# A change to a kernel

A Trainium2 kernel in Tile for eight cores. Each change is traced through the code before it is run; then its result is given, and at the end why.

## The inputs

From the reference program:

~~~python
D_MODEL = 1024
BATCH = 1
SEQ = 512
DEPTH = 1
N_HEADS_A = 8
HEAD_DIM_A = 64
N_IDX_HEADS = 16
IDX_DIM = 64
TOPK_MAX = 256
N_HEADS_B = 8
QK_NOPE_DIM = 64
QK_ROPE_DIM = 32
V_DIM_B = 64
Q_LORA = 384
KV_LORA = 256
D_MIX = N_HEADS_A * HEAD_DIM_A + N_HEADS_B * V_DIM_B
D_FF = 2816
ROPE_THETA = 10000.0
EPS = 1e-6
Q_BLOCK = 128
PROJ_SIZES = (
    N_HEADS_A * HEAD_DIM_A,
    HEAD_DIM_A,
    HEAD_DIM_A,
    N_IDX_HEADS * IDX_DIM,
    IDX_DIM,
    N_IDX_HEADS,
    Q_LORA,
    KV_LORA,
    QK_ROPE_DIM,
)
D_PROJ = sum(PROJ_SIZES)
kernel_name = "hybrid_dsa_mla_macaron"
_drawn_inputs = setup_float32
def setup_float32(seed: int = 0) -> dict:
    key = jax.random.key(0)
    ks = jax.random.split(key, 20)
    def w(k, shape, fan_in):
        return jax.random.normal(k, shape, jnp.float32) * (fan_in ** -0.5)
    def gain(k, shape):
        return 1.0 + 0.1 * jax.random.normal(k, shape, jnp.float32)
    L = DEPTH
    return {
        "x": jax.random.normal(ks[0], (BATCH, SEQ, D_MODEL), jnp.float32),
        "g_ffn1": gain(ks[1], (L, D_MODEL)),
        "w1_gate": w(ks[2], (L, D_MODEL, D_FF), D_MODEL),
        "w1_up": w(ks[3], (L, D_MODEL, D_FF), D_MODEL),
        "w1_down": w(ks[4], (L, D_FF, D_MODEL), D_FF),
        "g_mix": gain(ks[5], (L, D_MODEL)),
        "w_in": w(ks[6], (L, D_MODEL, D_PROJ), D_MODEL),
        "g_q_lat": gain(ks[7], (L, Q_LORA)),
        "g_kv_lat": gain(ks[8], (L, KV_LORA)),
        "w_uq": w(ks[9], (L, Q_LORA, N_HEADS_B * (QK_NOPE_DIM + QK_ROPE_DIM)), Q_LORA),
        "w_ukv": w(ks[10], (L, KV_LORA, N_HEADS_B * (QK_NOPE_DIM + V_DIM_B)), KV_LORA),
        "w_out": w(ks[11], (L, D_MIX, D_MODEL), D_MIX),
        "g_ffn2": gain(ks[12], (L, D_MODEL)),
        "w2_gate": w(ks[13], (L, D_MODEL, D_FF), D_MODEL),
        "w2_up": w(ks[14], (L, D_MODEL, D_FF), D_MODEL),
        "w2_down": w(ks[15], (L, D_FF, D_MODEL), D_FF),
        "g_final": gain(ks[16], (D_MODEL,)),
    }
def setup_float32(seed=0):
    import zlib
    import numpy as np
    out = dict(_drawn_inputs(seed))
    spreads = {}
    factors = {'g_q_lat': 5.571, 'g_kv_lat': 3.918, 'g_ffn2': 3.705}
    for name, (base, spread) in spreads.items():
        noise = np.random.default_rng([zlib.crc32(name.encode()), seed]).standard_normal(out[name].shape)
        drawn = base * np.exp(spread * noise) if base else spread * noise
        out[name] = __import__('jax').numpy.asarray(drawn.astype(out[name].dtype))
    for name, factor in factors.items():
        out[name] = (out[name] * factor).astype(out[name].dtype)
    return out
def setup_inputs():
    return {k: jnp.asarray(v).astype(jnp.bfloat16) for k, v in setup_float32(0).items()}
~~~

## The kernel

This version passes the check below. Parts that the changes do not touch are left out, as marked.

~~~python
import numpy as np
import concourse.bass as bass
from concourse import mybir
F32 = mybir.dt.float32
F16 = mybir.dt.float16
BF16 = mybir.dt.bfloat16
ALU = mybir.AluOpType
ACTF = mybir.ActivationFunctionType
AX = mybir.AxisListType
NEG = -1.0e30
EPS = 1e-6
ALLC = ("core_a", "core_b", "hbm")
def input_shard_spec():
    return {
        "w1_gate": (None, None, ALLC),
        "w1_up": (None, None, ALLC),
        "w1_down": (None, ALLC, None),
    }
def _np_bf16():
    import ml_dtypes
    return ml_dtypes.bfloat16
def _rope_np(dim):
    pos = np.arange(512, dtype=np.float32)
    inv = (10000.0 ** (-np.arange(0, dim, 2, dtype=np.float32) / dim)).astype(np.float32)
    ang = pos[:, None] * inv[None, :]
    return np.cos(ang), np.sin(ang)
def _tables():
    c64, s64 = _rope_np(64)
    c32, s32 = _rope_np(32)
# ... lines 30 to 46 left out
def kernel(tc, ins, outs):
    nc = tc.nc
    PE, DVE, ACT, POOL, SP = nc.tensor, nc.vector, nc.scalar, nc.gpsimd, nc.sync
    GR = [list(range(8))]
# ... lines 51 to 64 left out
    gsel_d = nc.inline_tensor(np.repeat(np.eye(2), 64, axis=1).astype(_np_bf16()), name="gsel")
    pid = SP.partition_id()
    from contextlib import ExitStack
    with ExitStack() as es:
        big = es.enter_context(tc.sbuf_pool(name="big", bufs=1))
        sb = es.enter_context(tc.sbuf_pool(name="sb", bufs=1))
# ... lines 71 to 75 left out
        KB = S0 + 25088
        def bt(shape, dt, off, name, bufs=1):
            return big.tile(shape, dt, name=name, offset=off, bufs=bufs)
        WO = S0 + 8704
        XD = D0 + 45056
        w2g = [bt([128, 2, 8, 352], BF16, G0 + c * 11264, f"w2g{c}") for c in range(4)]
# ... lines 82 to 84 left out
        wb = bt([128, 8, 752], BF16, D0 + 17408, "wb")
        wkq = bt([128, 8, 1152], BF16, D0 + 17408 + 12032, "wkq")
        wkv = wkq[:, :, 0:128]
        wqi = wkq[:, :, 128:1152]
        wqa = bt([128, 8, 512], BF16, D0 + 17408 + 30464, "wqa")
        wuq = bt([128, 3, 768], BF16, S0, "wuq")
        wukv = bt([128, 2, 1024], BF16, S0 + 4608, "wukv")
# ... lines 92 to 96 left out
        ysb = bt([128, 4, 1024], BF16, U0 + 27648, "ysb")
        recv = bt([128, 4, 1024], BF16, U0 + 35840, "recv")
        def rsqrt(dst, src, p0=0, p1=128):
            n = src.free_size()
            return POOL.tensor_tensor(dst, src, mhalf[p0:p1, 0:n], ALU.pow)
        loads = []
        def dep(a, b, sync=True):
            kind = mybir.DependencyClass.Sync if sync else mybir.DependencyClass.NoSync
            tc.add_manual_dep(a.ins, b.ins.name, mybir.DependencyInfo(kind, mybir.DependencyReason.DATA), reason="order")
        queue = []
        def ld(out, in_, depth=4, after=None, small=False):
            ins_ = SP.dma_start(out=out, in_=in_)
            if after is not None:
                dep(ins_, after)
            if queue:
                dep(ins_, queue[-1], False)
            queue.append(ins_)
            if not small:
                if len(loads) >= depth:
                    dep(ins_, loads[-depth])
                loads.append(ins_)
            return ins_
        def P(shape=(128, 512), dt=F32, tag="mm", bufs=5, name="pm"):
            return ps.tile(list(shape), dt, tag=tag, bufs=bufs, name=name)
        c16t = sb.tile([128, 256], F16, name="c16t")
        cbt = sb.tile([128, 384], BF16, name="cbt")
        ext = sb.tile([128, 8, 8, 16], BF16, name="ext")
        extf = ext[:].rearrange("p i h a -> p (i h a)")
        p2t = sb.tile([128, 128], F32, name="p2t")
        tab = sb.tile([128, 160], F16, name="tab")
        mask = sb.tile([128, 768], BF16, name="mask")
        xo = sb.tile([128, 512], BF16, name="xo")
        g1r = sb.tile([8, 128], BF16, name="g1r")
        gmix = sb.tile([128, 512], BF16, name="gmix")
        gf2 = sb.tile([128, 512], BF16, name="gf2")
        gfin = sb.tile([128, 512], BF16, name="gfin")
        gq = sb.tile([64, 384], BF16, name="gq")
        gkv = sb.tile([128, 256], BF16, name="gkv")
        w_first = []
        def warm(n, after=None, wz=extf, sync=True, d_=None, tag="sc"):
            if d_ is None:
                d_ = ps.tile([128, 512], F32, tag=tag, bufs={"sc": 1, "tp": 2, "mm": 5}[tag], name="dummy")
            m_ = None
            for i_ in range(n):
                m_ = PE.matmul(d_[:], lhsT=wz[:, 0:128], rhs=wz[:, 0:512], start=True, stop=True)
                if i_ == 0:
                    w_first.append(m_)
                if after is not None and i_ == 0:
                    dep(m_, after, sync)
            return m_
        mhalf = sb.tile([128, 4], F32, name="mhalf")
        POOL.memset(mhalf[:, 0:1], -0.5)
        POOL.memset(mhalf[:, 1:2], -1.0)
        identF = c16t[:, 0:128]
        pair16 = c16t[:, 128:256]
        identB = cbt[:, 0:128]
        x_in = ins["x"][0]
        zero = bt([128, 512], BF16, G0, "zero")
# ... lines 155 to 160 left out
        ld(g1r[:], ins["g_ffn1"][0].rearrange("(k p) -> k p", p=128), small=True)
        def ld_w1(w, nm):
            for q in range(2):
                ld(w[:, 4 * q:4 * q + 4, :], ins[nm][0].rearrange("(k p) f -> p k f", p=128)[:, 4 * q:4 * q + 4, :], depth=99)
# ... lines 165 to 174 left out
        gsel = sb.tile([2, 128], BF16, name="gsel")
        ld(gsel[:], gsel_d[:, :], small=True)
        grow = bt([2, 3, 512], BF16, S0 + 25088 - 3072, "grow")
        for gi, gn in enumerate(("g_mix", "g_ffn2", "g_final")):
# ... lines 179 to 188 left out
        w2g_v = ins["w2_gate"][0].rearrange("(k p) (h c f) -> c h p k f", p=128, h=2, c=4)
        w2u_v = ins["w2_up"][0].rearrange("(k p) (h c f) -> c h p k f", p=128, h=2, c=4)
        w2d_v = ins["w2_down"][0].rearrange("(h j p) d -> h p j d", p=128, h=2)
        def ld2(t, v, c, after=None):
            for h in range(2):
                for q in range(2):
                    ld(t[:, h, 4 * q:4 * q + 4, :], v[c, h][:, 4 * q:4 * q + 4, :], after=after)
                    after = None
        g1T = sb.tile([128, 8], F32, name="g1T")
        g1rb = sb.tile([8, 128], F16, name="g1rb")
        DVE.tensor_copy(g1rb[:], g1r[:])
        g1p = P((128, 8), F16, tag="tp", bufs=2, name="g1p")
        PE.transpose(g1p[:], g1rb[:], c16t[0:8, 0:8])
        DVE.tensor_copy(g1T[:], g1p[:])
        junk = sb.tile([128, 1024], BF16, name="junk")
        junk2 = bt([128, 1024], BF16, WO + 2048, "junk2")
        warm(8, None, zero)
        dgs = []
        warm_z = zero
        pows = []
        evs = []
        def prep(b):
            ms = sb.tile([128, 1], F32, name="ms", bufs=4)
            rs1 = sb.tile([128, 1], F32, name="rs1", bufs=4)
            msb = sb.tile([128, 1], F32, name="msb", bufs=4)
            sq_ = ACT.activation(junk[:, 0:512], xt[:, b, 0:512], ACTF.Square, scale=1.0 / 32.0, accum_out=ms[:])
            ttr_ = DVE.tensor_tensor_reduce(junk2[:, 0:512], xt[:, b, 512:1024], xt[:, b, 512:1024], 1.0 / 1024.0, EPS, ALU.mult, ALU.add, msb[:])
            if b > 1:
                dep(ttr_, evs[1][0], False)
                dep(sq_, evs[1][1], False)
            DVE.tensor_tensor(ms[:], ms[:], msb[:], ALU.add)
            pows.append(rsqrt(rs1[:], ms[:]))
            dgx = bt([128, 128], F16, WO + 4096, "dgx", bufs=4)
            dgs.append(DVE.tensor_scalar(dgx[:], identF, rs1[:], None, ALU.mult))
            for q in range(2):
                tpx = P((128, 4, 128), name="tpx")
                for k in range(4):
                    mt_ = PE.matmul(tpx[:, k, :], lhsT=xt[:, b, 512 * q + 128 * k:512 * q + 128 * k + 128], rhs=dgx[:], start=True, stop=True)
                if q == 0:
                    e0 = DVE.tensor_tensor(hT[:, 0:4, 128 * b:128 * b + 128], tpx[:],
                                      g1T[:, 0:4].unsqueeze(2).to_broadcast([128, 4, 128]), ALU.mult)
                else:
                    for k in range(4):
                        e1 = ACT.activation(hT[:, 4 + k, 128 * b:128 * b + 128], tpx[:, k, :], ACTF.Copy, scale=g1T[:, 4 + k:5 + k])
            evs.append((e0, e1))
            if b < 2:
                warm(3, mt_, zero, False)
        prep(0)
        prep(1)
        DVE.tensor_copy(p2t[:], pair16)
        fsz = [128, 128, 96]
        pgs = {}
        def gu_mm(half, ft, wi_):
            m = fsz[ft]
            if wi_ == 0:
                pgs[ft] = P(name="pg")
            pg = pgs[ft]
            w, o = ((w1g, 0), (w1u, 256))[wi_]
            for k in range(8):
                PE.matmul(pg[0:m, o:o + 256], lhsT=w[:, k, 128 * ft:128 * ft + m],
                          rhs=hT[:, k, 256 * half:256 * half + 256], start=(k == 0), stop=(k == 7))
        def gu_act(half, ft):
            m = fsz[ft]
            pg = pgs[ft]
            sil = bt([128, 256], F32, WO, "sil", bufs=2)
            i_ = ACT.activation(sil[0:m, :], pg[0:m, 0:256], ACTF.Silu)
            DVE.tensor_tensor(act1[0:m, ft, 256 * half:256 * half + 256], sil[0:m, :], pg[0:m, 256:512], ALU.mult)
            return i_
        def gu(half, ft):
            gu_mm(half, ft, 0)
            gu_mm(half, ft, 1)
            return gu_act(half, ft)
        POOL.tensor_copy(ext[:], identB.rearrange("p (i a) -> p i a", a=16).unsqueeze(2).to_broadcast([128, 8, 8, 16]))
        for gi, gt in enumerate((gmix, gf2, gfin)):
            pgb = P(tag="tp", bufs=2, name="pgb")
            PE.matmul(pgb[:], lhsT=gsel[:], rhs=grow[:, gi, :], start=True, stop=True)
            ACT.copy(gt[:], pgb[:])
        def down(b):
            for dh in range(2):
                pd = P(name="pd")
                for ft in range(3):
                    m = fsz[ft]
                    mm_ = PE.matmul(pd[:], lhsT=act1[0:m, ft, 128 * b:128 * b + 128],
                              rhs=w1d[0:m, ft, 512 * dh:512 * dh + 512], start=(ft == 0), stop=(ft == 2))
                if dh == 0:
                    ACT.copy(ysb[:, b, 0:512], pd[:])
                else:
                    ev_ = DVE.tensor_copy(ysb[:, b, 512:1024], pd[:])
            incs.append(cc.remote_dma_broadcast_einops(recv[:, b, :], ysb[:, b, :], remote_sem=cc.sems[b],
                                                       rearrange="R (S a) c -> S (R a) c", sizes={"S": 8}))
            return ev_, mm_
        for ft in range(3):
            gu_mm(0, ft, 0)
# ... lines 282 to 288 left out
        with tc.collective(replica_groups=GR, shared_outs=[recv[:]], sems=4) as cc:
# ... lines 290 to 294 left out
            down(2)
            last_down, last_mm = down(3)
            for b in range(4):
                cc.wait_inc(cc.sems[b], incs[b], acquire=[recv[:, b, :]])
        dep(ACT.preload_act_table(ACTF.Exp), last_silu, False)
        warm(6, last_mm, sync=False)
        for b in range(4):
            for dh in range(2):
                pr_l = PE.matmul(pr[64 * dh:64 * dh + 64, :], lhsT=cbt[:, 128 + 64 * b:192 + 64 * b],
                          rhs=recv[:, b, 512 * dh:512 * dh + 512], start=(b == 0), stop=(b == 3))
        x1 = sb.tile([128, 512], F32, name="x1")
        def x1_add(o):
            return DVE.tensor_tensor(x1[:, o], pr[:, o], xo[:, o], ALU.add)
        ld(w2g[0][:, 0, 0:4, :], w2g_v[0, 0][:, 0:4, :])
        ld(wuq[:], ins["w_uq"][0].rearrange("(k p) f -> p k f", p=128))
        ld(mask[:], mask_d[bass.ds(pid, 1), :, :].rearrange("r p f -> (r p) f"), small=True)
        for q in range(2):
            ld(wqa[:, 4 * q:4 * q + 4, :], win[:, 4 * q:4 * q + 4, 0:512], after=last_down if q == 0 else None)
        ld(wukv[:], ins["w_ukv"][0].rearrange("(k p) f -> p k f", p=128))
        ld(w2g[0][:, 0, 4:8, :], w2g_v[0, 0][:, 4:8, :])
        for q in range(2):
            ld(w2g[0][:, 1, 4 * q:4 * q + 4, :], w2g_v[0, 1][:, 4 * q:4 * q + 4, :])
        ld(w2g[1][:, 0, 0:4, :], w2g_v[1, 0][:, 0:4, :])
        def norm_rows(add, xsrc, g, dst, nm, n_warm=0, pre=None):
            if pre is not None:
                warm(pre[0], pre[1], sync=False, tag="mm")
            s_ = sb.tile([128, 3], F32, name=nm + "s")
            POOL.memset(s_[:, 2:3], 0.5 * EPS)
            pp = P((128, 3), F32, tag="tp", bufs=2, name=nm + "p")
            for i in range(2):
                o = slice(256 * i, 256 * i + 256)
                add(o)
                ACT.activation(junk[:, o], xsrc[:, o], ACTF.Square, scale=1.0 / 32.0, accum_out=s_[:, i:i + 1])
            m_ = PE.matmul(pp[:], lhsT=p2t[:], rhs=s_[:], start=True, stop=True)
            if n_warm:
                warm(n_warm, m_, sync=False)
            r_ = sb.tile([128, 1], F32, name=nm + "r")
            DVE.tensor_reduce(r_[:], pp[:], axis=AX.X, op=ALU.add)
            rsqrt(r_[:], r_[:])
            for i in range(2):
                o = slice(256 * i, 256 * i + 256)
                l_ = DVE.scalar_tensor_tensor(dst[:, o], xsrc[:, o], r_[:], g[:, o], ALU.mult, ALU.mult)
            return l_
        def transpose4(src, nm, n_warm=0):
            dsts = []
            for i in range(2):
                tp_ = P((128, 2, 128), F16, tag="tp", bufs=2, name=nm + "tp")
                for j in range(2):
                    t_ = PE.transpose(tp_[:, j, :], src[:, 256 * i + 128 * j:256 * i + 128 * j + 128], identF)
                if n_warm and i == 1:
                    warm(n_warm, t_, sync=False)
                dst = sb.tile([128, 2, 128], F16, name=nm + str(i))
                (ACT.copy if i == 0 else DVE.tensor_copy)(dst[:], tp_[:])
                dsts.append(dst)
            return dsts
        hm = sb.tile([128, 512], F16, name="hm")
        norm_rows(x1_add, x1, gmix, hm, "nm", 5, (2, pr_l))
        hmT = transpose4(hm, "hmT", 2)
        def hk(hT_, k):
            return hT_[(k % 4) // 2][:, k % 2, 64 * (k // 4):64 * (k // 4) + 64]
        pki = P((128, 64), name="pki")
# ... lines 356 to 358 left out
        C64, S64, C32, S32 = tab[:, 0:32], tab[:, 32:64], tab[:, 64:80], tab[:, 80:96]
        def rope(eng, dst, src, p0, p1, nh, hd, C, S, nm, dt=F16, off=None):
            n = p1 - p0
            if off is None:
                ta = sb.tile([128, nh, 2, hd], dt, name=nm + "a")
                tb = sb.tile([128, nh, 2, hd], dt, name=nm + "b")
            else:
                ta = bt([128, nh, 2, hd], dt, off, nm + "a")
                tb = bt([128, nh, 2, hd], dt, off + 1024, nm + "b")
            sv = src.rearrange("p h (t d) -> p h t d", t=2)
            Cb = C[p0:p1, :].unsqueeze(1).unsqueeze(1).to_broadcast([n, nh, 2, hd])
            Sb = S[p0:p1, :].unsqueeze(1).to_broadcast([n, nh, hd])
            eng.tensor_tensor(ta[p0:p1], sv, Cb, ALU.mult)
            eng.tensor_tensor(tb[p0:p1, :, 0, :], sv[:, :, 1, :], Sb, ALU.mult)
            eng.tensor_tensor(tb[p0:p1, :, 1, :], sv[:, :, 0, :], Sb, ALU.mult)
            dv = dst.rearrange("p h (t d) -> p h t d", t=2)
            eng.tensor_tensor(dv[:, :, 0, :], ta[p0:p1, :, 0, :], tb[p0:p1, :, 0, :], ALU.subtract)
            return eng.tensor_tensor(dv[:, :, 1, :], ta[p0:p1, :, 1, :], tb[p0:p1, :, 1, :], ALU.add)
        pqi = P(name="pqi")
        pqi_m = []
        for k in range(8):
            for h in range(2):
                pqi_m.append(PE.matmul(pqi[64 * h:64 * h + 64, :], lhsT=hk(hmT, k), rhs=wqi[:, k, 512 * h:512 * h + 512], start=(k == 0), stop=(k == 7)))
        wi16 = sb.tile([64, 16], F16, name="wi16")
        pkq = P(name="pkq")
        for k in range(8):
            pkq_1 = PE.matmul(pkq[0:64, 0:384], lhsT=hk(hmT, k), rhs=wb[:, k, 80:464], start=(k == 0), stop=(k == 7))
            for (o, src) in ((0, wb[:, k, 464:752]), (288, wkv[:, k, :])):
                pkq_l = PE.matmul(pkq[64:128, o:o + src.free_size()], lhsT=hk(hmT, k), rhs=src, start=(k == 0 and o == 0), stop=(k == 7 and o == 288),
                          skip_group_check=True)
        ks = sb.tile([128, 5, 128], F16, name="ks")
        ksb = sb.tile([128, 224], F16, name="ksb")
        kss = sb.tile([128, 2], F32, name="kss")
        krr = sb.tile([128, 32], F16, name="krr")
        mine = sb.tile([128, 5, 64], F16, name="mine")
        kvall = bt([128, 5, 8, 64], F16, U0 + 22528, "kvall")
        idk = c16t[64:128, 64:128]
        qiT = sb.tile([128, 4, 128], F16, name="qiT")
        with tc.collective(replica_groups=GR, shared_outs=[kvall[:]], sems=2) as cc:
            with tc.high_priority():
                DVE.tensor_copy(ksb[64:128, 160:224], pki[64:128, :])
                rki_l = rope(DVE, ks[64:128, 0:1, 0:64], ksb[64:128, 160:224].unsqueeze(1), 64, 128, 1, 32, C64, S64, "rki")
                wi_c = DVE.tensor_copy(wi16[:], pki[0:64, 0:16])
                dep(wi_c, rki_l, False)
                tk = P((128, 64), F16, tag="tp", bufs=2, name="tk")
                for o in (0, 64):
                    tk_l = PE.transpose(tk[o:o + 64, :], ks[64:128, 0, 0:64], idk)
                    dep(tk_l, pqi_m[15], False)
                ACT.copy(mine[:, 0, :], tk[:])
                inc0 = cc.remote_dma_broadcast_einops(kvall[:, 0:1], mine[:, 0:1, :], remote_sem=cc.sems[0], repeat="R p j t -> S p j R t")
                kq = sb.tile([128, 384], F32, name="kq")
                kq_i = ACT.copy(kq[:], pkq[:, 0:384])
                pw = P((128, 16), F32, tag="tp", bufs=2, name="pw")
                pw_i = PE.matmul(pw[:], lhsT=c16t[0:64, 128:256], rhs=wi16[:], start=True, stop=True)
                wcol = sb.tile([128, 8], F16, name="wcol")
                DVE.tensor_copy(wcol[0:64, :], pw[0:64, 0:8])
                DVE.tensor_copy(wcol[64:128, :], pw[64:128, 8:16])
                wsel = sb.tile([128, 8, 64], F16, name="wsel")
                POOL.tensor_tensor(wsel[:], pair16[:, 0:64].unsqueeze(1).to_broadcast([128, 8, 64]), wcol[:].unsqueeze(2).to_broadcast([128, 8, 64]), ALU.mult)
                for q in range(2):
                    qis = bt([128, 4, 64], F16, WO + 4096, "qis", bufs=2)
                    qis_i = ACT.copy(qis[:].rearrange("p h d -> p (h d)"), pqi[:, 256 * q:256 * q + 256])
                    qir = bt([128, 256], F16, WO + 5120, "qir", bufs=2)
                    rq_ = rope(DVE, qir[:].rearrange("p (h d) -> p h d", d=64), qis[:], 0, 128, 4, 32, C64, S64, f"rqi{q}", off=WO + 6144 + 2048 * q)
                    if q == 0:
                        qir_l = rq_
                    tqi = P((128, 2, 128), F16, tag="tp", bufs=2, name="tqi")
                    for j in range(2):
                        tqi_l = PE.transpose(tqi[:, j, :], qir[:, 128 * j:128 * j + 128], identF)
                    if q == 0:
                        dep(tqi_l, pkq_l, False)
                    ACT.copy(qiT[:, 2 * q:2 * q + 2, :], tqi[:])
                DVE.tensor_copy(ksb[64:128, 0:160], pkq[64:128, 256:416])
                rope(DVE, ks[64:128, 1:2, 0:64], ksb[64:128, 32:96].unsqueeze(1), 64, 128, 1, 32, C64, S64, "rka")
                ACT.activation(junk[64:128, 0:256], kq[64:128, 0:256], ACTF.Square, scale=1.0 / 16.0, accum_out=kss[64:128, 0:1])
                POOL.tensor_scalar(kss[64:128, 0:1], kss[64:128, 0:1], EPS, None, ALU.add)
                rsqrt(kss[64:128, 1:2], kss[64:128, 0:1], 64, 128)
                css = sb.tile([64, 2], F32, name="css")
# ... lines 437 to 449 left out
                cqn = sb.tile([64, 384], F16, name="cqn")
# ... lines 451 to 453 left out
            cc.wait_inc(cc.sems[1], inc1, acquire=[kvall[:, 1:5]])
        def kblk(j, p0, p1, b=None):
            v = kvall[p0:p1, j, :, :].rearrange("p r t -> p (r t)")
            return v if b is None else v[:, 128 * b:128 * b + 128]
        w2u = [bt([128, 2, 8, 352], BF16, U0 + c * 11264, f"w2u{c}") for c in range(4)]
        w2d = [bt([128, 11, 1024], BF16, D0 + h * 22528, f"w2d{h}") for h in range(2)]
        ld(w2g[1][:, 0, 4:8, :], w2g_v[1, 0][:, 4:8, :], after=qir_l)
        for q in range(2):
            ld(w2g[1][:, 1, 4 * q:4 * q + 4, :], w2g_v[1, 1][:, 4 * q:4 * q + 4, :])
        for q in range(4):
            ld(wout[:, 2 * q:2 * q + 2, :], ins["w_out"][0].rearrange("(k p) f -> p k f", p=128)[:, 2 * q:2 * q + 2, :],
               after=mine_i if q == 1 else None)
        for c in range(2, 4):
            ld2(w2g[c], w2g_v, c)
        for c in range(2):
            ld2(w2u[c], w2u_v, c)
        def ld_d(*js):
            for j0 in js:
                for h in range(2):
                    j1 = min(j0 + 2, 11)
                    ld(w2d[h][:, j0:j1, :], w2d_v[h][:, j0:j1, :])
# ... lines 475 to 479 left out
        maskb = sb.tile([128, 256], BF16, name="maskb")
        POOL.tensor_copy(maskb[:], mask[:, 512:768])
        PE.matmul(psc[:], lhsT=identB, rhs=maskb[:], start=True, stop=False, skip_group_check=True)
        pi_mm = []
        rls, psc_mm = [], []
        def idx_score(c):
            j, par = c // 2, c % 2
            pi = P(name="pi")
            pi_mm.append(PE.matmul(pi[:], lhsT=qiT[64 * par:64 * par + 64, j, :],
                      rhs=kvall[64 * par:64 * par + 64, 0, :, :].rearrange("p r (b a) -> p b r a", b=4), start=True, stop=True))
            return pi
        pis = [idx_score(c) for c in range(4)]
        pqa_l = []
        pqa = P(name="pqa")
        for k in range(8):
            for h in range(2):
                pqa_l.append(PE.matmul(pqa[64 * h:64 * h + 64, 0:256], lhsT=hk(hmT, k), rhs=wqa[:, k, 256 * h:256 * h + 256], start=(k == 0), stop=(k == 7)))
        for t_ in tk2_l:
            dep(t_, pi_mm[3], False)
        for c in range(8):
            if c % 2 == 0 and c and c + 3 < 8:
# ... lines 501 to 509 left out
        last_psc = psc_mm[-1]
        dep(css_i, rls[0], False)
        dep(stt_i, rls[1], False)
        dep(cqn_i, mine_i, False)
        dep(tk2_l[-2], psc_mm[3], False)
        dep(pqa_l[0], pi_mm[3], False)
        dep(psc_mm[0], pqa_l[-1], False)
        qas = sb.tile([128, 4, 64], F16, name="qas")
        qas_i = ACT.activation(qas[:].rearrange("p h d -> p (h d)"), pqa[:, 0:256], ACTF.Copy, scale=-0.125)
        dep(qas_i, rls[4], False)
        qar = sb.tile([128, 256], F16, name="qar")
        rope(POOL, qar[:].rearrange("p (h d) -> p h d", d=64), qas[:], 0, 128, 4, 32, C64, S64, "rqa")
        tcq = P((128, 3, 64), F16, tag="tp", bufs=2, name="tcq")
        for j in range(3):
            PE.transpose(tcq[:, j, :], cqn[:, 128 * j:128 * j + 128], c16t[0:64, 0:64])
        cqT = sb.tile([128, 3, 64], F16, name="cqT")
        ACT.copy(cqT[:], tcq[:])
        pq = P((128, 384), name="pq")
        for k in range(3):
            for h in range(2):
                pq_l = PE.matmul(pq[64 * h:64 * h + 64, :], lhsT=cqT[:, k, :], rhs=wuq[:, k, 384 * h:384 * h + 384], start=(k == 0), stop=(k == 2))
        pq4 = pq[:].rearrange("p (h d) -> p h d", h=4)
        qn = sb.tile([128, 4, 64], F16, name="qn")
        qpr = sb.tile([128, 4, 32], F16, name="qpr")
        ACT.activation(qpr[:], pq4[:, :, 64:96], ACTF.Copy, scale=-(96.0 ** -0.5))
        ACT.activation(qn[:], pq4[:, :, 0:64], ACTF.Copy, scale=-(96.0 ** -0.5))
        qrp = sb.tile([128, 4, 32], F16, name="qrp")
        rope(POOL, qrp[:], qpr[:], 0, 128, 4, 16, C32, S32, "rqp")
        tq = P((128, 2, 128), F16, tag="tp", bufs=2, name="tq")
        for j in range(2):
            PE.transpose(tq[:, j, :], qn[:, 2 * j:2 * j + 2, :].rearrange("p h d -> p (h d)"), identF)
        qT = sb.tile([128, 3, 128], F16, name="qT")
        ACT.copy(qT[:, 0:2, :], tq[:])
        kT = bt([128, 4, 512], F16, U0 + 22528 + 9216, "kT")
        vn = bt([128, 4, 512], F16, U0 + 22528 + 17408, "vn")
        for m in range(4):
            pk = P(name="pk")
            for kk in range(2):
                for par in range(2):
                    h = 2 * m + par
                    PE.matmul(pk[64 * par:64 * par + 64, :], lhsT=wukv[:, kk, 128 * h:128 * h + 64], rhs=kblk(3 + kk, 0, 128),
                              start=(kk == 0), stop=(kk == 1))
            ACT.copy(kT[:, m, :], pk[:])
        tq2 = P((128, 128), F16, tag="tp", bufs=2, name="tq2")
        dep(PE.transpose(tq2[:], qrp[:].rearrange("p h d -> p (h d)"), identF), last_psc, False)
        ACT.copy(qT[:, 2, :], tq2[:])
        for b in range(4):
            pv = P(name="pv")
            for kk in range(2):
                PE.matmul(pv[:], lhsT=kblk(3 + kk, 0, 128, b), rhs=wukv[:, kk, :].rearrange("p (h t d) -> p h t d", t=2, d=64)[:, :, 1, :],
                          start=(kk == 0), stop=(kk == 1))
            ACT.copy(vn[:, b, :], pv[:])
        tva = P((128, 4, 64), F16, tag="tp", bufs=2, name="tva")
        for b in range(4):
            PE.transpose(tva[:, b, :], kan[64:128, 128 * b:128 * b + 128], c16t[64:128, 64:128])
        van = sb.tile([128, 4, 64], F16, name="van")
        ACT.copy(van[:], tva[:])
        tqa = P((64, 4, 128), F16, tag="tp", bufs=2, name="tqa")
        for j in range(4):
            PE.transpose(tqa[:, j, :], qar[:, 64 * j:64 * j + 64], identF)
        qaT = sb.tile([64, 4, 128], F16, name="qaT")
        for j in range(4):
            ACT.copy(qaT[:].rearrange("p b (h j a) -> p j h b a", h=2, j=4)[:, j], tqa[:, j, :].rearrange("p (h b a) -> p h b a", h=2, b=4))
        sw = bt([128, 256], F32, A0 + 6144, "sw")
        m_s = bt([128, 136], F32, A0 + 7168, "m_s")
        m_r = bt([128, 136], F32, A0 + 7712, "m_r")
        selm = bt([128, 256], BF16, A0 + 16384, "selm")
        thr = sb.tile([128, 1], F32, name="thr")
        POOL.memset(m_s[:, 0:1], -NEG)
        with tc.high_priority():
            cur = psc
            tk_i = []
            for it in range(16):
                m8 = m_s[:, 1 + 8 * it:9 + 8 * it]
                tk_i.append(DVE.max(m8, cur[:]))
                if it < 15:
                    DVE.match_replace(sw[:], m8, cur[:], 3.0 * NEG)
                    cur = sw
            for h in range(2):
                DVE.tensor_copy(m_r[64 * (1 - h):64 * (1 - h) + 64, 0:129], m_s[64 * h:64 * h + 64, 128::-1])
            DVE.tensor_tensor(m_r[:, 0:129], m_r[:, 0:129], m_s[:, 0:129], ALU.min)
            DVE.reduce_max(thr[:], m_r[:, 0:129], axis=AX.X)
            DVE.tensor_scalar(thr[:], thr[:], NEG * 0.5, None, ALU.max)
            DVE.tensor_scalar(selm[:], psc[:], thr[:], -NEG, ALU.is_lt, ALU.mult)
        mixT = sb.tile([128, 8, 64], F16, name="mixT")
        def softmax_T(S_ps, jj, nm):
            st = sb.tile([128, 3], F32, name=nm + "st", bufs=4)
            sm = bt([128, 512], F32, XD, "smx", bufs=2)
            red_ = DVE.tensor_tensor_reduce(sm[:], S_ps[:], mask[:, 0:512], 1.0, 3.0e38, ALU.add, ALU.min, st[:, 0:1])
            dep(red_, tk_i[5 + jj], False)
            dep(tk_i[6 + jj], red_, False)
            pe_ = bt([128, 512], F16, XD + 4096, "pexp", bufs=2)
            ACT.activation(pe_[:], sm[:], ACTF.Exp, bias=st[:, 0:1], scale=-1.0, accum_out=st[:, 1:2])
            POOL.tensor_tensor(st[:, 2:3], st[:, 1:2], mhalf[:, 1:2], ALU.pow)
            dg = bt([128, 128], F16, XD + 6144, "diag", bufs=4)
            POOL.tensor_scalar(dg[:], identF, st[:, 2:3], None, ALU.mult)
            tp_ = P((128, 4, 128), name="tpp")
            for kt in range(4):
                PE.matmul(tp_[:, kt, :], lhsT=pe_[:, 128 * kt:128 * kt + 128], rhs=dg[:], start=True, stop=True)
            pt = sb.tile([128, 4, 128], F16, name="ptr", bufs=4)
            ACT.copy(pt[:], tp_[:])
            return pt
        def attn(base, make_S, mk, scale, vget, nm):
            S_all = [make_S(j) for j in range(4)]
            pts = [softmax_T(S_, jj, nm) for jj, S_ in enumerate(S_all)]
            return pts
        smla_i = []
        def S_mla(j):
            s_ = P(name="smla")
            o = 64 * (j % 2)
            PE.matmul(s_[:], lhsT=qT[32 * j:32 * j + 32, 2, :], rhs=kblk(2, 32 * j, 32 * j + 32), start=True, stop=False, skip_group_check=True,
                      tile_position=(32 * j, 0))
            for h in range(2):
                smla_i.append(PE.matmul(s_[64 * h:64 * h + 64, :], lhsT=qT[o:o + 64, j // 2, 64 * h:64 * h + 64], rhs=kT[o:o + 64, j // 2 + 2 * h, :],
                                        start=False, stop=True, skip_group_check=True))
            return s_
        pts = attn(4, S_mla, mask[:, 0:512], 96.0 ** -0.5, lambda h, kt: vn[:, kt, 64 * h:64 * h + 64], "mla")
        S_d = {}
        for b in (3, 2, 1, 0):
            n = 128 * (b + 1)
            S_d[b] = P(name="sdsa")
            PE.matmul(S_d[b][:, 0:n], lhsT=qaT[:, b, :], rhs=kan[0:64, 0:n], start=True, stop=False, skip_group_check=True)
        podf = P(tag="tp", bufs=2, name="pod")
        pod = podf[:, 0:256].rearrange("p (m b a) -> p m b a", m=4, b=4)
        px = P(tag="tp", bufs=2, name="px")
        def px_part(k):
            for dh in range(2):
                m_ = PE.matmul(px[64 * dh:64 * dh + 64, :], lhsT=mixT[:, k, :], rhs=wout[:, k, 512 * dh:512 * dh + 512], start=(k == 4), stop=(k == 3),
                               skip_group_check=True)
            return m_
        po = P((128, 4, 64), F32, name="po")
        for m in range(4):
            for par in range(2):
                h = 2 * m + par
                for kt in range(4):
                    po_i = PE.matmul(po[64 * par:64 * par + 64, m, :], lhsT=vn[:, kt, 64 * h:64 * h + 64],
                              rhs=pts[h % 4][:, kt, 64 * (h // 4):64 * (h // 4) + 64], start=(kt == 0), stop=(kt == 3))
        po_c = ACT.copy(mixT[:, 4:8, :], po[:])
        for k in range(4, 8):
            px_l = px_part(k)
        warm(5, tk_i[12], d_=podf)
        dep(w_first[-1], px_l, False)
        for b in (3, 2, 1, 0):
            n = 128 * (b + 1)
            n0 = min(n, 256)
            S_ = S_d[b]
            mk_i = PE.matmul(S_[:, 0:n0], lhsT=extf[:, 128 * b:128 * b + 128], rhs=selm[:, 0:n0], start=False, stop=(n <= 256),
# ... lines 657 to 660 left out
        warm(4, mk_i, sync=False)
        exd, cpd = [], []
        for b in (3, 2, 1, 0):
            n = 128 * (b + 1)
            S_ = S_d[b]
            st = sb.tile([128, 3], F32, name="dst", bufs=4)
# ... lines 667 to 670 left out
            dg = bt([128, 128], F16, XD + 6144, "diag", bufs=4)
            dgd = DVE.tensor_scalar(dg[:], identF, st[:, 2:3], None, ALU.mult)
            tp_ = P((128, 4, 128), name="tpd")
            for kt in range(b + 1):
                tpd_i = PE.matmul(tp_[:, kt, :], lhsT=pe_[:, 128 * kt:128 * kt + 128], rhs=dg[:], start=True, stop=True)
            pt = bt([128, 4, 128], F16, A0 + 17408, "ptd", bufs=4)
            if b in (1, 2):
                cpd.append(DVE.tensor_copy(pt[:, 0:b + 1, :], tp_[:, 0:b + 1, :]))
            else:
                cpd.append(ACT.copy(pt[:, 0:b + 1, :], tp_[:, 0:b + 1, :]))
            for kt in range(b + 1):
                for par in range(2):
                    pod_i = PE.matmul(pod[64 * par:64 * par + 64, :, b, :], lhsT=van[:, kt, :],
                              rhs=pt[:, kt, :].rearrange("p (m t a) -> p t m a", m=4, t=2)[:, par], start=(kt == 0), stop=(kt == b))
        dep(cpd[0], exd[3], False)
        dep(cpd[1], dgd, False)
        last_exp = ACT.copy(mixT[:, 0:4, :], pod[:].rearrange("p m b a -> p m (b a)"))
        dep(ACT.preload_act_table(ACTF.Silu), last_exp, False)
        for k in range(4):
            px_last = px_part(k)
        x2 = x1
        h2 = sb.tile([128, 512], F16, name="hm")
# ... lines 693 to 701 left out
        py = P(tag="sc", bufs=1, name="py")
# ... lines 703 to 731 left out
        fin = sb.tile([128, 512], BF16, name="fin")
# ... lines 733 to 743 left out
~~~

## The check

Each version is built for the chip and then run in the instruction-level simulator with its race detector on. The run must end, and the outputs must be finite and agree with the reference within bounds. A version can fail by a data race, a semaphore race, a deadlock, NaN or inf, wrong values, a read of memory that it has not written, or a refusal by the build. The simulator fills memory that was never written with NaN and refuses most reads of bytes that still belong to an earlier tile. Tile gives a tile its slot at its first write; tiles of one tag take their slots in the order in which the code first writes them, while other ready work may be reordered; a deadlock over slots is found when the kernel is built. The race detector takes semaphore waits and drains, with what follows from them, as order. Queue order serves between TensorE's matmuls and transposes, except in the row-tile case below; on another engine it does not order a compute instruction's write after an earlier compute instruction's read, whatever the distance. It also counts as data races, when nothing orders them, two engines on one PSUM bank and 32-partition quadrant, reads included; two matmuls from different row tiles of one tiling mode into one bank and quadrant; and two Pool instructions in which different Q7 cores both read or both write the same 16 partitions, the cores being counted from each operand's start partition. A wait on an engine's compute instruction covers its earlier compute instructions. Most reads of SBUF or PSUM bytes last written under another tensor's name are refused, padding included.

## Change 1, to the kernel above

~~~diff
--- before.py
+++ after.py
@@ -196,16 +196,17 @@
                     after = None
         g1T = sb.tile([128, 8], F32, name="g1T")
         g1rb = sb.tile([8, 128], F16, name="g1rb")
-        DVE.tensor_copy(g1rb[:], g1r[:])
+        g1_a = DVE.tensor_copy(g1rb[:], g1r[:])
         g1p = P((128, 8), F16, tag="tp", bufs=2, name="g1p")
         PE.transpose(g1p[:], g1rb[:], c16t[0:8, 0:8])
-        DVE.tensor_copy(g1T[:], g1p[:])
+        g1_b = DVE.tensor_copy(g1T[:], g1p[:])
         junk = sb.tile([128, 1024], BF16, name="junk")
         junk2 = bt([128, 1024], BF16, WO + 2048, "junk2")
         warm(8, None, zero)
         dgs = []
         warm_z = zero
         pows = []
+        ttrs, msa = [], []
         evs = []
         def prep(b):
             ms = sb.tile([128, 1], F32, name="ms", bufs=4)
@@ -216,7 +217,8 @@
             if b > 1:
                 dep(ttr_, evs[1][0], False)
                 dep(sq_, evs[1][1], False)
-            DVE.tensor_tensor(ms[:], ms[:], msb[:], ALU.add)
+            ttrs.append(ttr_)
+            msa.append(DVE.tensor_tensor(ms[:], ms[:], msb[:], ALU.add))
             pows.append(rsqrt(rs1[:], ms[:]))
             dgx = bt([128, 128], F16, WO + 4096, "dgx", bufs=4)
             dgs.append(DVE.tensor_scalar(dgx[:], identF, rs1[:], None, ALU.mult))
@@ -232,10 +234,15 @@
                         e1 = ACT.activation(hT[:, 4 + k, 128 * b:128 * b + 128], tpx[:, k, :], ACTF.Copy, scale=g1T[:, 4 + k:5 + k])
             evs.append((e0, e1))
             if b < 2:
-                warm(3, mt_, zero, False)
+                warm(1 + 2 * b, mt_, zero, False)
         prep(0)
         prep(1)
-        DVE.tensor_copy(p2t[:], pair16)
+        p2_i = DVE.tensor_copy(p2t[:], pair16)
+        dep(ttrs[1], msa[0], False)
+        dep(g1_a, msa[0], False)
+        dep(ttrs[1], g1_a, False)
+        dep(g1_b, dgs[0], False)
+        dep(p2_i, evs[1][0], False)
         fsz = [128, 128, 96]
         pgs = {}
         def gu_mm(half, ft, wi_):
@@ -259,10 +266,6 @@
             gu_mm(half, ft, 1)
             return gu_act(half, ft)
         POOL.tensor_copy(ext[:], identB.rearrange("p (i a) -> p i a", a=16).unsqueeze(2).to_broadcast([128, 8, 8, 16]))
-        for gi, gt in enumerate((gmix, gf2, gfin)):
-            pgb = P(tag="tp", bufs=2, name="pgb")
-            PE.matmul(pgb[:], lhsT=gsel[:], rhs=grow[:, gi, :], start=True, stop=True)
-            ACT.copy(gt[:], pgb[:])
         def down(b):
             for dh in range(2):
                 pd = P(name="pd")
@@ -272,8 +275,11 @@
                               rhs=w1d[0:m, ft, 512 * dh:512 * dh + 512], start=(ft == 0), stop=(ft == 2))
                 if dh == 0:
                     ACT.copy(ysb[:, b, 0:512], pd[:])
+                elif b < 3:
+                    ev_ = DVE.tensor_copy(ysb[:, b, 512:1024], pd[:])
                 else:
-                    ev_ = DVE.tensor_copy(ysb[:, b, 512:1024], pd[:])
+                    ACT.copy(ysb[:, b, 512:768], pd[:, 0:256])
+                    ev_ = DVE.tensor_copy(ysb[:, b, 768:1024], pd[:, 256:512])
             incs.append(cc.remote_dma_broadcast_einops(recv[:, b, :], ysb[:, b, :], remote_sem=cc.sems[b],
                                                        rearrange="R (S a) c -> S (R a) c", sizes={"S": 8}))
             return ev_, mm_
@@ -297,7 +303,12 @@
             for b in range(4):
                 cc.wait_inc(cc.sems[b], incs[b], acquire=[recv[:, b, :]])
         dep(ACT.preload_act_table(ACTF.Exp), last_silu, False)
-        warm(6, last_mm, sync=False)
+        for gi, gt in enumerate((gmix, gf2, gfin)):
+            pgb = P(tag="tp", bufs=2, name="pgb")
+            m_ = PE.matmul(pgb[:], lhsT=gsel[:], rhs=grow[:, gi, :], start=True, stop=True)
+            ACT.copy(gt[:], pgb[:])
+            dep(m_, last_mm, False)
+        warm(3, m_, sync=False)
         for b in range(4):
             for dh in range(2):
                 pr_l = PE.matmul(pr[64 * dh:64 * dh + 64, :], lhsT=cbt[:, 128 + 64 * b:192 + 64 * b],
@@ -312,9 +323,7 @@
             ld(wqa[:, 4 * q:4 * q + 4, :], win[:, 4 * q:4 * q + 4, 0:512], after=last_down if q == 0 else None)
         ld(wukv[:], ins["w_ukv"][0].rearrange("(k p) f -> p k f", p=128))
         ld(w2g[0][:, 0, 4:8, :], w2g_v[0, 0][:, 4:8, :])
-        for q in range(2):
-            ld(w2g[0][:, 1, 4 * q:4 * q + 4, :], w2g_v[0, 1][:, 4 * q:4 * q + 4, :])
-        ld(w2g[1][:, 0, 0:4, :], w2g_v[1, 0][:, 0:4, :])
+        ld(w2g[0][:, 1, 0:4, :], w2g_v[0, 1][:, 0:4, :])
         def norm_rows(add, xsrc, g, dst, nm, n_warm=0, pre=None):
             if pre is not None:
                 warm(pre[0], pre[1], sync=False, tag="mm")
@@ -374,15 +383,19 @@
             dv = dst.rearrange("p h (t d) -> p h t d", t=2)
             eng.tensor_tensor(dv[:, :, 0, :], ta[p0:p1, :, 0, :], tb[p0:p1, :, 0, :], ALU.subtract)
             return eng.tensor_tensor(dv[:, :, 1, :], ta[p0:p1, :, 1, :], tb[p0:p1, :, 1, :], ALU.add)
-        pqi = P(name="pqi")
-        pqi_m = []
-        for k in range(8):
-            for h in range(2):
-                pqi_m.append(PE.matmul(pqi[64 * h:64 * h + 64, :], lhsT=hk(hmT, k), rhs=wqi[:, k, 512 * h:512 * h + 512], start=(k == 0), stop=(k == 7)))
+        pqis, pqi_m = [], []
+        for q in range(2):
+            pqi = P((128, 256), name="pqi")
+            pqis.append(pqi)
+            for k in range(8):
+                for h in range(2):
+                    pqi_m.append(PE.matmul(pqi[64 * h:64 * h + 64, :], lhsT=hk(hmT, k), rhs=wqi[:, k, 512 * h + 256 * q:512 * h + 256 * q + 256],
+                                           start=(k == 0), stop=(k == 7)))
         wi16 = sb.tile([64, 16], F16, name="wi16")
+        pkq_mm = []
         pkq = P(name="pkq")
         for k in range(8):
-            pkq_1 = PE.matmul(pkq[0:64, 0:384], lhsT=hk(hmT, k), rhs=wb[:, k, 80:464], start=(k == 0), stop=(k == 7))
+            pkq_mm.append(PE.matmul(pkq[0:64, 0:384], lhsT=hk(hmT, k), rhs=wb[:, k, 80:464], start=(k == 0), stop=(k == 7)))
             for (o, src) in ((0, wb[:, k, 464:752]), (288, wkv[:, k, :])):
                 pkq_l = PE.matmul(pkq[64:128, o:o + src.free_size()], lhsT=hk(hmT, k), rhs=src, start=(k == 0 and o == 0), stop=(k == 7 and o == 288),
                           skip_group_check=True)
@@ -404,7 +417,8 @@
                 for o in (0, 64):
                     tk_l = PE.transpose(tk[o:o + 64, :], ks[64:128, 0, 0:64], idk)
                     dep(tk_l, pqi_m[15], False)
-                ACT.copy(mine[:, 0, :], tk[:])
+                mine0_i = ACT.copy(mine[:, 0, :], tk[:])
+                dep(pqi_m[16], tk_l, False)
                 inc0 = cc.remote_dma_broadcast_einops(kvall[:, 0:1], mine[:, 0:1, :], remote_sem=cc.sems[0], repeat="R p j t -> S p j R t")
                 kq = sb.tile([128, 384], F32, name="kq")
                 kq_i = ACT.copy(kq[:], pkq[:, 0:384])
@@ -417,7 +431,7 @@
                 POOL.tensor_tensor(wsel[:], pair16[:, 0:64].unsqueeze(1).to_broadcast([128, 8, 64]), wcol[:].unsqueeze(2).to_broadcast([128, 8, 64]), ALU.mult)
                 for q in range(2):
                     qis = bt([128, 4, 64], F16, WO + 4096, "qis", bufs=2)
-                    qis_i = ACT.copy(qis[:].rearrange("p h d -> p (h d)"), pqi[:, 256 * q:256 * q + 256])
+                    qis_i = ACT.copy(qis[:].rearrange("p h d -> p (h d)"), pqis[q][:])
                     qir = bt([128, 256], F16, WO + 5120, "qir", bufs=2)
                     rq_ = rope(DVE, qir[:].rearrange("p (h d) -> p h d", d=64), qis[:], 0, 128, 4, 32, C64, S64, f"rqi{q}", off=WO + 6144 + 2048 * q)
                     if q == 0:
@@ -426,7 +440,7 @@
                     for j in range(2):
                         tqi_l = PE.transpose(tqi[:, j, :], qir[:, 128 * j:128 * j + 128], identF)
                     if q == 0:
-                        dep(tqi_l, pkq_l, False)
+                        dep(pkq_mm[0], pqi_m[31], False)
                     ACT.copy(qiT[:, 2 * q:2 * q + 2, :], tqi[:])
                 DVE.tensor_copy(ksb[64:128, 0:160], pkq[64:128, 256:416])
                 rope(DVE, ks[64:128, 1:2, 0:64], ksb[64:128, 32:96].unsqueeze(1), 64, 128, 1, 32, C64, S64, "rka")
@@ -457,7 +471,9 @@
             return v if b is None else v[:, 128 * b:128 * b + 128]
         w2u = [bt([128, 2, 8, 352], BF16, U0 + c * 11264, f"w2u{c}") for c in range(4)]
         w2d = [bt([128, 11, 1024], BF16, D0 + h * 22528, f"w2d{h}") for h in range(2)]
-        ld(w2g[1][:, 0, 4:8, :], w2g_v[1, 0][:, 4:8, :], after=qir_l)
+        ld(w2g[0][:, 1, 4:8, :], w2g_v[0, 1][:, 4:8, :], after=mine0_i)
+        ld(w2g[1][:, 0, 0:4, :], w2g_v[1, 0][:, 0:4, :])
+        ld(w2g[1][:, 0, 4:8, :], w2g_v[1, 0][:, 4:8, :])
         for q in range(2):
             ld(w2g[1][:, 1, 4 * q:4 * q + 4, :], w2g_v[1, 1][:, 4 * q:4 * q + 4, :])
         for q in range(4):
@@ -494,6 +510,7 @@
         for k in range(8):
             for h in range(2):
                 pqa_l.append(PE.matmul(pqa[64 * h:64 * h + 64, 0:256], lhsT=hk(hmT, k), rhs=wqa[:, k, 256 * h:256 * h + 256], start=(k == 0), stop=(k == 7)))
+        dep(pkq_mm[4], pi_mm[3], False)
         for t_ in tk2_l:
             dep(t_, pi_mm[3], False)
         for c in range(8):
@@ -514,11 +531,6 @@
         dep(tk2_l[-2], psc_mm[3], False)
         dep(pqa_l[0], pi_mm[3], False)
         dep(psc_mm[0], pqa_l[-1], False)
-        qas = sb.tile([128, 4, 64], F16, name="qas")
-        qas_i = ACT.activation(qas[:].rearrange("p h d -> p (h d)"), pqa[:, 0:256], ACTF.Copy, scale=-0.125)
-        dep(qas_i, rls[4], False)
-        qar = sb.tile([128, 256], F16, name="qar")
-        rope(POOL, qar[:].rearrange("p (h d) -> p h d", d=64), qas[:], 0, 128, 4, 32, C64, S64, "rqa")
         tcq = P((128, 3, 64), F16, tag="tp", bufs=2, name="tcq")
         for j in range(3):
             PE.transpose(tcq[:, j, :], cqn[:, 128 * j:128 * j + 128], c16t[0:64, 0:64])
@@ -532,7 +544,7 @@
         qn = sb.tile([128, 4, 64], F16, name="qn")
         qpr = sb.tile([128, 4, 32], F16, name="qpr")
         ACT.activation(qpr[:], pq4[:, :, 64:96], ACTF.Copy, scale=-(96.0 ** -0.5))
-        ACT.activation(qn[:], pq4[:, :, 0:64], ACTF.Copy, scale=-(96.0 ** -0.5))
+        qn_i = ACT.activation(qn[:], pq4[:, :, 0:64], ACTF.Copy, scale=-(96.0 ** -0.5))
         qrp = sb.tile([128, 4, 32], F16, name="qrp")
         rope(POOL, qrp[:], qpr[:], 0, 128, 4, 16, C32, S32, "rqp")
         tq = P((128, 2, 128), F16, tag="tp", bufs=2, name="tq")
@@ -540,6 +552,11 @@
             PE.transpose(tq[:, j, :], qn[:, 2 * j:2 * j + 2, :].rearrange("p h d -> p (h d)"), identF)
         qT = sb.tile([128, 3, 128], F16, name="qT")
         ACT.copy(qT[:, 0:2, :], tq[:])
+        qas = sb.tile([128, 4, 64], F16, name="qas")
+        qas_i = ACT.activation(qas[:].rearrange("p h d -> p (h d)"), pqa[:, 0:256], ACTF.Copy, scale=-0.125)
+        dep(qas_i, qn_i, False)
+        qar = sb.tile([128, 256], F16, name="qar")
+        rope(POOL, qar[:].rearrange("p (h d) -> p h d", d=64), qas[:], 0, 128, 4, 32, C64, S64, "rqa")
         kT = bt([128, 4, 512], F16, U0 + 22528 + 9216, "kT")
         vn = bt([128, 4, 512], F16, U0 + 22528 + 17408, "vn")
         for m in range(4):
@@ -547,17 +564,19 @@
             for kk in range(2):
                 for par in range(2):
                     h = 2 * m + par
-                    PE.matmul(pk[64 * par:64 * par + 64, :], lhsT=wukv[:, kk, 128 * h:128 * h + 64], rhs=kblk(3 + kk, 0, 128),
+                    pk_l = PE.matmul(pk[64 * par:64 * par + 64, :], lhsT=wukv[:, kk, 128 * h:128 * h + 64], rhs=kblk(3 + kk, 0, 128),
                               start=(kk == 0), stop=(kk == 1))
             ACT.copy(kT[:, m, :], pk[:])
         tq2 = P((128, 128), F16, tag="tp", bufs=2, name="tq2")
-        dep(PE.transpose(tq2[:], qrp[:].rearrange("p h d -> p (h d)"), identF), last_psc, False)
+        tq2_i = PE.transpose(tq2[:], qrp[:].rearrange("p h d -> p (h d)"), identF)
+        dep(tq2_i, pk_l, False)
         ACT.copy(qT[:, 2, :], tq2[:])
+        pv_mm = []
         for b in range(4):
             pv = P(name="pv")
             for kk in range(2):
-                PE.matmul(pv[:], lhsT=kblk(3 + kk, 0, 128, b), rhs=wukv[:, kk, :].rearrange("p (h t d) -> p h t d", t=2, d=64)[:, :, 1, :],
-                          start=(kk == 0), stop=(kk == 1))
+                pv_mm.append(PE.matmul(pv[:], lhsT=kblk(3 + kk, 0, 128, b), rhs=wukv[:, kk, :].rearrange("p (h t d) -> p h t d", t=2, d=64)[:, :, 1, :],
+                                       start=(kk == 0), stop=(kk == 1)))
             ACT.copy(vn[:, b, :], pv[:])
         tva = P((128, 4, 64), F16, tag="tp", bufs=2, name="tva")
         for b in range(4):
@@ -576,6 +595,7 @@
         selm = bt([128, 256], BF16, A0 + 16384, "selm")
         thr = sb.tile([128, 1], F32, name="thr")
         POOL.memset(m_s[:, 0:1], -NEG)
+        POOL.memset(m_r[:, 129:130], NEG * 0.5)
         with tc.high_priority():
             cur = psc
             tk_i = []
@@ -586,10 +606,8 @@
                     DVE.match_replace(sw[:], m8, cur[:], 3.0 * NEG)
                     cur = sw
             for h in range(2):
-                DVE.tensor_copy(m_r[64 * (1 - h):64 * (1 - h) + 64, 0:129], m_s[64 * h:64 * h + 64, 128::-1])
-            DVE.tensor_tensor(m_r[:, 0:129], m_r[:, 0:129], m_s[:, 0:129], ALU.min)
-            DVE.reduce_max(thr[:], m_r[:, 0:129], axis=AX.X)
-            DVE.tensor_scalar(thr[:], thr[:], NEG * 0.5, None, ALU.max)
+                DVE.tensor_tensor(m_r[64 * h:64 * h + 64, 0:129], m_s[64 * h:64 * h + 64, 0:129], m_s[64 * (1 - h):64 * (1 - h) + 64, 128::-1], ALU.min)
+            DVE.reduce_max(thr[:], m_r[:, 0:130], axis=AX.X)
             DVE.tensor_scalar(selm[:], psc[:], thr[:], -NEG, ALU.is_lt, ALU.mult)
         mixT = sb.tile([128, 8, 64], F16, name="mixT")
         def softmax_T(S_ps, jj, nm):
@@ -622,6 +640,8 @@
             for h in range(2):
                 smla_i.append(PE.matmul(s_[64 * h:64 * h + 64, :], lhsT=qT[o:o + 64, j // 2, 64 * h:64 * h + 64], rhs=kT[o:o + 64, j // 2 + 2 * h, :],
                                         start=False, stop=True, skip_group_check=True))
+            if j < 3:
+                dep(pv_mm[2 * j + 2], smla_i[-1], False)
             return s_
         pts = attn(4, S_mla, mask[:, 0:512], 96.0 ** -0.5, lambda h, kt: vn[:, kt, 64 * h:64 * h + 64], "mla")
         S_d = {}
@@ -647,7 +667,7 @@
         po_c = ACT.copy(mixT[:, 4:8, :], po[:])
         for k in range(4, 8):
             px_l = px_part(k)
-        warm(5, tk_i[12], d_=podf)
+        warm(6, tk_i[13], d_=podf)
         dep(w_first[-1], px_l, False)
         for b in (3, 2, 1, 0):
             n = 128 * (b + 1)
@@ -673,6 +693,8 @@
             tp_ = P((128, 4, 128), name="tpd")
             for kt in range(b + 1):
                 tpd_i = PE.matmul(tp_[:, kt, :], lhsT=pe_[:, 128 * kt:128 * kt + 128], rhs=dg[:], start=True, stop=True)
+            if b:
+                warm(2 if b > 1 else 1, tpd_i, sync=False)
             pt = bt([128, 4, 128], F16, A0 + 17408, "ptd", bufs=4)
             if b in (1, 2):
                 cpd.append(DVE.tensor_copy(pt[:, 0:b + 1, :], tp_[:, 0:b + 1, :]))
@@ -684,6 +706,7 @@
                               rhs=pt[:, kt, :].rearrange("p (m t a) -> p t m a", m=4, t=2)[:, par], start=(kt == 0), stop=(kt == b))
         dep(cpd[0], exd[3], False)
         dep(cpd[1], dgd, False)
+        warm(2, pod_i, sync=False)
         last_exp = ACT.copy(mixT[:, 0:4, :], pod[:].rearrange("p m b a -> p m (b a)"))
         dep(ACT.preload_act_table(ACTF.Silu), last_exp, False)
         for k in range(4):
~~~

### Trace

1. Hunks in the diff's order.
 - `g1_a`, `g1_b`, `ttrs`, `msa`: names, plus NoSync edges around `prep`; the warm count becomes `1 + 2 * b`.
 - `pgb` loop (tag "tp", 2 bufs) moves from before `down` to after the first collective; it reads `grow` and writes `gmix`, `gf2`, `gfin`.
 - `down(3)`: the second `pd` half is split between ACT and DVE.
 - Two of the `w2g[0]`/`w2g[1]` loads move later in the code, one after `mine0_i`.
 - `pqi` becomes two `[128, 256]` "mm" tiles; new edges on `pqi_m[16]`, `pkq_mm[0]`, `pkq_mm[4]`.
 - `qas`/`qar` move below `qT`; `tq2_i` now waits on `pk_l`.
 - `pv_mm` list; `m_r` gains column 129; the threshold steps are merged.
 - `dep(pv_mm[2 * j + 2], smla_i[-1], False)` inside `S_mla`.
 - More warm matmuls on tag "sc".

2. Direction of an edge. `ld` uses `dep(ins_, after)`, so `dep(a, b)` makes a wait for b. Early edges: `g1_a` waits `msa[0]`, `ttrs[1]` waits `msa[0]` and `g1_a`, `g1_b` waits `dgs[0]`, `p2_i` waits `evs[1][0]`. `msa[0]` needs `ms` and `msb` of block 0, and `dgs[0]` needs `rs1` and `identF`; neither reads `g1T`. The order msa[0], g1_a, ttrs[1] and dgs[0], g1_b, evs has no return edge.

3. Is `grow` still intact at the later read? It occupies S0+22016 to S0+25088. If `wout` starts at WO = S0+8704 (its line is left out), its 16384 bytes end at S0+25088 and cover `grow`, but its first load is traced after the moved loop, so its slot waits for `grow` to be released. The printed WO temporaries reach S0+18944. `act1` and others are placed in left-out lines and cannot be checked. Readers of `gmix` are still traced after its `ACT.copy`.

4. `pgb`: three tiles, two slots; the third waits for the first `ACT.copy`, which waits only for its matmul. `dep(m_, last_mm)` points backwards in the code. This holds together.

5. `down(3)`: ACT reads `pd[:, 0:256]` and DVE `pd[:, 256:512]`, one bank, all quadrants. Could those reads collide? Both belong to one tensor, and Tile serialises a same-bank pair of two engines within a tensor. `ysb[:, 3, 512:768]` and `768:1024` cover the old 512:1024, so the broadcast reads written bytes.

6. Loads. `w2g[0][:, 1, 0:4, :]` is followed by `4:8` later; `w2g[1][:, 0]` still receives 0:4 and 4:8. `mine0_i` needs `tk`, which needs `pki`, `pqi_m[15]` and weights loaded earlier on the SP chain. No circle through SP.

7. `pqi` split. q=0 gives `pqi_m[0..15]`, q=1 gives `[16..31]`; the rhs columns are 512h+256q to +256, the same products as before. `pqis[q][:]` replaces the 256-column slice. `tk_l` waits `pqi_m[15]`, and `pqi_m[16]` waits `tk_l`: no circle, and "tk" has another tag.

8. `dep(pkq_mm[4], pi_mm[3], False)`. Printed "mm" order: `pki`, `pqi`0, `pqi`1, `pkq`, `pi`0 fill five slots; `pi`1 needs `pki` free, `pi`2 and `pi`3 need the two `qis_i` copies. None reads `pkq`. `pkq`'s first write is `pkq_mm[0]`, which may precede the `pi` tiles. Does `pi_mm[3]` need `inc1`, which comes after `pkq`? The unchanged `for t_ in tk2_l: dep(t_, pi_mm[3], False)` places index scoring before the second transposes; the wait on `sems[0]` is left out. No circle shows here.

9. `qas_i` now waits `qn_i`, so `pqa` keeps its slot while `pq` is written. With five slots and one held, `pq` can take a slot that a `pi` tile has freed, since Tile allocates from a free pool. Under a fixed rotation `pq` would land on `pqa`'s slot and stall; the free pool closes this, with less margin than before.

10. `tq2_i` waiting `pk_l`: the pk matmuls are traced earlier and use "mm", `tq2` uses "tp". No circle.

11. Threshold. Before, `m_r` was the swapped and reversed `m_s`, then the min with `m_s`, then the max, then the floor NEG/2. Now for h=0 it is min(`m_s[0:64, 0:129]`, `m_s[64:128, 128::-1]`), the same pairing, and column 129 supplies the floor to `reduce_max` over 130 columns. Values are unchanged, and each column is written before the read.
 Is the operand form legal? The two SBUF inputs start at partitions 0 and 64. The Trainium skill's VectorE page says the compiler back end compares the start partitions of `tensor_tensor`'s SBUF inputs and refuses a difference with NCC_IBIR297. Tile, on the other hand, handles the quadrant hang by added waits, so it accepts such an instruction. Whether this check's build runs that verifier is not shown. The old code copied across partitions first. This remains an open build risk.

12. `S_mla` edges. `pv = P(name="pv")` and `s_ = P(name="smla")` both take the default `tag="mm"`, `bufs=5`. The code writes pv0, pv1, pv2, pv3, then smla0 to smla3. `pv_mm` has two entries per b, so `pv_mm[2]`, `[4]`, `[6]` are the kk=0 matmuls of b = 1, 2, 3: the first writes of pv1, pv2, pv3.
 - j=0: `smla_i[-1]` is `smla_i[1]`, in smla0; `pv_mm[2]` waits for it.
 - j=1: `pv_mm[4]` waits `smla_i[3]`, in smla1.
 - j=2: `pv_mm[6]` waits `smla_i[5]`, in smla2.
 - j=3: no edge.

13. Can smla0 be written before pv1? As data, yes: it reads `qT`, `kT` and `kblk(2, ...)`, not `vn`. Even with five slots free, though, tiles of one tag get their first writes in code order. So smla0's first write must follow those of pv1, pv2 and pv3, while pv1's first write must follow `smla_i[1]`, which follows smla0's first write. This is a closed circle: pv1 waits for smla0, smla0 waits its turn behind pv1.

14. Does a detail release it? NoSync drops the semaphore, not the ordering edge. `dep(pkq_mm[4], ...)` in step 8 escaped because index 4 is not a first write; index 2j+2 here always is, since 2 matmuls per b make even indices kk=0. No tag argument separates `smla` from `pv`.

15. Remaining places. `warm(6, tk_i[13], d_=podf)` writes a tile whose later `pod` matmuls start with `start=True` and whose PE order is kept. The dummy tiles on "sc" come after `selm` has read `psc` through `mk_i`, and `warm(2, pod_i)` has no reader. These are harmless.

16. Weighing. Step 13 is a circle on every schedule, met while Tile places the instructions, before any back-end operand check could look at step 11. Race, values and coverage show nothing printed. The forecast is a deadlock found at build: pv1's first write waits on smla0, which the "mm" tag places after pv3.

Verdict before the run: it deadlocks (chance of passing: 15 in 100).

### Result

The version deadlocked.

~~~text
concourse.bass_interp.DeadlockException: Deadlock detected!
Tile finall_1480 (needed by I-1481, InstRemoteDMABroadcastHostgenTriggerAnt from kernel.py::758) is waiting for a slot of tag 'offset=0 bytes=8192 bufs=1 align_bytes=32' of pool 'big' (bufs=1); live tiles on the bytes of that tag's free slots: w2g0_105.
Tile w2u2_713 (needed by I-1235, InstDMACopy from kernel.py::108) is waiting for a slot of tag 'offset=67584 bytes=11264 bufs=1 align_bytes=32' of pool 'big' (bufs=1); live tiles on the bytes of that tag's free slots: kT_857, kvall_618, m_r_921, m_s_920, sw_919.
If tiles on the same bytes must be live at the same time, give one of them other bytes, for example with offset= or a larger ring window.
Core 0, ins I-891, InstMatmult from kernel.py::578 deadlocked waiting for instruction I-965, InstMatmult from kernel.py::641 to start in instruction I-891
Core 0, ins I-892, InstMatmult from kernel.py::578 deadlocked waiting for instruction I-891, InstMatmult from kernel.py::578 to start in instruction I-892
Core 0, ins I-893, InstTensorCopy from kernel.py::580 deadlocked waiting for instruction I-892, InstMatmult from kernel.py::578 to complete in instruction I-893
Core 0, ins I-895, InstMatmult from kernel.py::578 deadlocked waiting for instruction I-969, InstMatmult from kernel.py::641 to start in instruction I-895
Core 0, ins I-895, InstMatmult from kernel.py::578 deadlocked waiting for instruction I-891, InstMatmult from kernel.py::578 to start in instruction I-895
Core 0, ins I-897, InstTensorCopy from kernel.py::580 deadlocked waiting for instruction I-896, InstMatmult from kernel.py::578 to complete in instruction I-897
Core 0, ins I-899, InstMatmult from kernel.py::578 deadlocked waiting for instruction I-895, InstMatmult from concourse/ker
~~~

## Trying a fix

Steps 12 and 13 found this circle: I-891 and I-895 at line 578 are the first writes of pv1 and pv2, waiting for I-965 and I-969 at line 641, the last matmuls of smla0 and smla1. The cut message's slot waits follow. First writes must alternate in code.

~~~diff
--- before.py
+++ after.py
@@ -573,5 +573,5 @@
         ACT.copy(qT[:, 2, :], tq2[:])
         pv_mm = []
-        for b in range(4):
+        def pv_block(b):
             pv = P(name="pv")
             for kk in range(2):
@@ -579,4 +579,5 @@
                                        start=(kk == 0), stop=(kk == 1)))
             ACT.copy(vn[:, b, :], pv[:])
+        pv_block(0)
         tva = P((128, 4, 64), F16, tag="tp", bufs=2, name="tva")
         for b in range(4):
@@ -642,4 +643,5 @@
                                         start=False, stop=True, skip_group_check=True))
             if j < 3:
+                pv_block(j + 1)
                 dep(pv_mm[2 * j + 2], smla_i[-1], False)
             return s_
~~~

The "mm" order becomes pv0, smla0, pv1, smla1, pv2, smla2, pv3, smla3, so every kept edge points backwards. At smla3 at most four smla tiles and pv3 need the five slots, and pv3 leaves through an ACT copy. All of `vn` is still written before `po` is traced. The remaining risk is a hidden second fault, chiefly the threshold `tensor_tensor` whose SBUF inputs start at partitions 0 and 64. Chance of passing: 74 in 100.

The patched version passed the check.

The run confirms that code order `pv0`, `smla0`, `pv1` cures the deadlock with all three edges kept; nothing of the change is given up. It was not run on a chip. "First writes must alternate in code" is too strong: deleting the edges would also open this circle.

## Why change 1 failed

The check's rule decides the case: tiles of one tag are first written in the order in which the code writes them, whatever slots are free. Before the change no edge tied `pv` to `smla`, so nothing opposed the code order of all `pv` tiles before all `smla` tiles. That protected these lines.

On a chip. The build stops while the instructions are being ordered, so no program exists and nothing reaches a chip.

The trace in hindsight. The forecast was right, and steps 12 and 13 decided it. Step 3 is false where it says "the printed WO temporaries reach S0+18944": the last one starts at WO+9216 and holds 512 bytes, so it ends at S0+18432. Step 15 is too wide where it says that the dummy tiles on "sc" come after `selm`: `warm(1 + 2 * b, mt_, zero, False)` and `warm(3, m_, sync=False)` use that tag too and are traced before it. Neither touches the verdict.

The named doubt of step 11, the `tensor_tensor` with inputs at partitions 0 and 64, stays in the patched version, and the check's build accepts it. The Trainium skill's VectorE page still says that the compiler back end refuses it. Steps 3, 6 and 8 leaned in part on left-out lines, as did step 15 for the place of `psc`.

To carry over. When an added order edge makes a tile's first write wait for an instruction on another tile of the same tag, check which tile the code writes first; if the awaited tile comes later, the edge closes a circle however many slots are free.
